# A change to a kernel

A Trainium2 kernel in raw Bass. Each change is traced through the code before it is run; then its result is given, and at the end why.

## The inputs

From the reference program:

~~~python
D_MODEL = 1024
BATCH = 1
SEQ = 512
DEPTH = 2
CTX_LEN = 256
GRID_W = 64
N_MIXERS = 3
EPS = 1e-6
ROPE_THETA = 10000.0
GLA_HEADS = 4
GLA_DK = D_MODEL // 2 // GLA_HEADS
GLA_DV = D_MODEL // GLA_HEADS
GLA_GATE_RANK = 16
GLA_TAU = 16.0
GLA_CHUNK = 64
DIFF_HD = 64
DIFF_HEADS = D_MODEL // (2 * DIFF_HD)
DIFF_QBLOCK = 128
SSD_DINNER = 2 * D_MODEL
SSD_HEADDIM = 64
SSD_HEADS = SSD_DINNER // SSD_HEADDIM
SSD_STATE = 128
SSD_GROUPS = 4
SSD_CONV = 5
SSD_CHUNK = 128
PEER_KEYS = 128
PEER_EXPERTS = PEER_KEYS * PEER_KEYS
PEER_HEADS = 8
PEER_DKEY = 256
PEER_TOPK = 16
PEER_CHUNK = 128
kernel_name = "hybrid_gla_diffattn_ssd_peer_dit"
~~~

The reference program's inputs, by name, type and shape:

~~~text
x: float32 [1, 512, 1024]
c: float32 [1, 1024]
ctx: float32 [1, 256, 1024]
c_ctx: float32 [1024]
norm1_g: float32 [2, 1024]
norm2_g: float32 [2, 1024]
w_mod: float32 [2, 1024, 6144]
b_mod: float32 [2, 6144]
peer_wq: float32 [2, 1024, 2048]
peer_subkeys: float32 [2, 2, 128, 128]
peer_u: float32 [2, 16384, 1024]
peer_v: float32 [2, 16384, 1024]
gla_w_in: float32 [1, 1024, 3104]
gla_w_alpha: float32 [1, 2, 16, 512]
gla_b_alpha: float32 [1, 2, 512]
gla_norm_g: float32 [1, 256]
gla_w_out: float32 [1, 1024, 1024]
diff_w_in: float32 [1, 1024, 3072]
diff_lambda: float32 [1, 4, 64]
diff_norm_g: float32 [1, 128]
diff_w_out: float32 [1, 1024, 1024]
ssd_w_in: float32 [0, 1024, 5184]
ssd_conv_w: float32 [0, 5, 3072]
ssd_conv_b: float32 [0, 3072]
ssd_dt_bias: float32 [0, 2, 32]
ssd_a_log: float32 [0, 2, 32]
ssd_d: float32 [0, 32]
ssd_norm_g: float32 [0, 2048]
ssd_w_out: float32 [0, 2048, 1024]
final_g: float32 [1024]
~~~

## The kernel

This version passes the check below. Parts that the changes do not touch are left out, as marked.

~~~python
import itertools
import math
from contextlib import ExitStack
import numpy as np
import concourse.bass as bass
from concourse import mybir
from concourse.alu_op_type import AluOpType as ALU
F32 = mybir.dt.float32
F32R = mybir.dt.float32r
U32 = mybir.dt.uint32
ACT = mybir.ActivationFunctionType
AX = mybir.AxisListType
ds = bass.ds
P = 128
D = 1024
C = D // P
NCTX = 256
NLAT = 512
T = NCTX + NLAT
# ... lines 20 to 22 left out
GLA_HEADS = 4
GLA_DV = D // GLA_HEADS
GLA_RANK = 16
GLA_TAU = 16.0
LEVELS = 7
TO_START, TO_END = LEVELS, LEVELS + 1
CHUNKS = T // P
# ... lines 30 to 32 left out
NMASK = 2 * LEVELS + 1
# ... lines 34 to 38 left out
KEYS = 128
# ... lines 40 to 44 left out
SPARSE_TILES = (3, 2)
GROUP = 2
QUAD = 4
TURN_UNITS = 2 * KEYS // QUAD
TURN_GLA, TURN_OUT = 8, (16, 12)
# ... lines 50 to 55 stand in the diff
PEER_ARENA = MIXER_ARENA - (U_SLOTS + V_SLOTS) * D - PART_ARENA - BEST
LOWEST = -3.0e38
def gla_range_sums():
    m = np.zeros((2, P, LEVELS + 2, P), np.float32)
    for t in range(P):
        for level in range(LEVELS):
# ... lines 62 to 74 left out
def gla_masks():
    m = np.zeros((P, NMASK, P), np.float32)
    for j in range(P):
        for i in range(P):
# ... lines 79 to 82 left out
            m[j, level if i > j else LEVELS + level, i] = 1
    return m.reshape(P, -1)
def rope_tables():
# ... lines 86 to 91 left out
    angle = np.tile(angle.T, (P // (HD // 2), 1)).astype(np.float64)
# ... lines 93 to 101 left out
class Chain:
# ... lines 103 to 110 left out
        at = self.base + self.n
        engine.wait_ge(self.sem, at if self.turn is None else self.turn * self.per + at)
    def done(self, engine, ins):
        self.inc(ins)
        self.wait(engine)
    def end(self, turns):
        assert self.n == self.per, self.n
        self.base += turns * self.per
        self.n, self.turn = 0, None
def build(nc, a, out):
    ctx = ExitStack()
    with ctx:
        def sem(name):
            return ctx.enter_context(nc.semaphore(name))
        def sb(name, width, dt=F32):
            return ctx.enter_context(nc.sbuf_tensor(name, [P, width], dt))
        B = Names()
        B.a, B.out = a, out
        held, kept, B.used = {}, {}, []
# ... lines 130 to 138 left out
        B.sem, B.kept = stage_sem, kept_sem
        B.u_in, B.v_in = ([sem(f"peer_{x}_row_in{s}") for s in range(n)] for x, n in (("u", U_SLOTS), ("v", V_SLOTS)))
        B.rows_before = 0
        B.u_rows = [nc.dram_tensor(f"u_rows{layer}", (KEYS * KEYS, D), F32, kind="Internal").ap() for layer in range(DEPTH)]
        B.ps = ctx.enter_context(nc.psum_tensor("ps", [P, 8, 512], F32))
        B.h = sb("hidden", C * T)[:, :].rearrange("p (c t) -> p c t", c=C)
        with nc.sbuf_tensor("mixer_in_parts", [P, C * T], F32R) as whole:
            B.x_r = whole[:, :].rearrange("p (c t) -> p c t", c=C)
        B.x = sb("mixer_in", C * T)[:, :].rearrange("p (c t) -> p c t", c=C)
        B.mod = sb("modulation", DEPTH * 6 * C * 2)[:, :].rearrange("p (l k c s) -> p l k c s", l=DEPTH, k=6, s=2)
        small = sb("small", 4 * C + C + 5 * 2)
        B.gains = small[:, 0:5 * C].rearrange("p (n c) -> p n c", n=5)
        B.mod_bias = sb("mod_bias", DEPTH * 6 * C)[:, :]
# ... lines 152 to 157 stand in the diff
            rows = whole[:, :].rearrange("p (s d) -> p s d", d=D)
            B.u_ring, B.v_ring = rows[:, 0:U_SLOTS, :], rows[:, U_SLOTS:, :]
        B.xr = sb("ffn_in_parts", 2 * C * T, F32R)[:, :].rearrange("p (s c t) -> p s c t", s=2, c=C)
        with nc.sbuf_tensor("spare_arena", [P, PART_ARENA], F32) as whole:
            B.spare_arena = whole
        B.part_arena = sb("part_arena", PART_ARENA, F32R)
        B.best = sb("best", BEST)
        with nc.sbuf_tensor("peer_part_arena", [P, PEER_ARENA], F32R) as whole:
            B.peer_arena_r = whole
        B.peer_arena = sb("peer_arena", PEER_ARENA)
        B.g_dram = nc.dram_tensor("gates", (T // TG, P, KEYS * TG), F32, kind="Internal").ap()
# ... lines 169 to 173 left out
        B.start_loads = [(B.h, a["hidden"]), (small[:, 0:5 * C], a["gains"])]
# ... lines 175 to 226 left out
class Arena:
    def __init__(self, ap):
        self.ap, self.at = ap, 0
    def take(self, width, dt=None):
        v = self.ap[:, self.at:self.at + width]
        self.at += width
        return v if dt is None else v.bitcast(dt)
class ModTiles:
    def __init__(self, B, arenas, name, first, per, at):
        self.B, self.first, self.per = B, first, per
# ... lines 237 to 240 left out
    def load(self, sp, n, slot):
        sp.wait_ge(self.used, n + 1)
        sp.dma_start(self.w[slot].rearrange("p m c n -> p m (c n)"),
                     self.B.a["w_mod"][ds(self.first + n * self.per, self.per)].rearrange("m p c n -> p m (c n)")
# ... lines 245 to 252 left out
    def add(self, dve, n, tiles):
        at = ds(self.first + n * tiles, tiles)
        dve.tensor_tensor(self.B.mod.rearrange("p l k c s -> p (l k c) s")[:, at, :], self.out[:, 0:tiles, :],
                          self.B.mod_bias[:, at].unsqueeze(2).to_broadcast([P, tiles, 2]), ALU.add).then_inc(self.added, 1)
class RowTurner:
    def __init__(self, B, first, count, inside, outside):
        self.first, self.count, self.inside, self.outside = first, count, inside, outside
# ... lines 260 to 264 left out
    def load(self, queue, n):
        s = n % len(self.inside)
        layer, at = divmod(self.first + n, TURN_UNITS)
# ... lines 268 to 286 left out
    def follow(self, queue, n):
        layer, at = divmod(self.first + n, TURN_UNITS)
# ... lines 289 to 300 left out
def modulation(B):
    QUADS = 2 * C // 4
    ar = Arena(B.mixer_arena)
# ... lines 304 to 307 left out
    cond_in, cond_ready, start_in, summed, moved, turned = (
        B.sem(x) for x in ("cond_in", "cond_ready", "start_in", "summed", "moved", "turn_turned"))
    w_in = [B.sem(f"tile_in{n}") for n in range(QUADS)]
    def sync(sp):
        sp.dma_start(raw, B.a["cond"]).then_inc(cond_in, 16)
        sp.dma_start(B.mod_bias, B.a["b_mod"]).then_inc(cond_in, 16)
        for n in range(QUADS):
            at = slice(4 * n, 4 * n + 4)
# ... lines 316 to 319 left out
        for to, at in B.start_loads:
            sp.dma_start(to, at).then_inc(start_in, 16)
        sp.wait_ge(start_in, 16 * len(B.start_loads))
    def tensor(pe):
        def turn(n):
            pe.wait_ge(moved, n + 1)
# ... lines 326 to 338 left out
    def scalar(act):
        act.wait_ge(cond_in, 48)
        act.activation(B.cond, raw, ACT.Silu).then_inc(cond_ready, 1)
        for n in range(QUADS):
            act.wait_ge(summed, n + 1)
            act.copy(across[:, 4 * n * P:(4 * n + 4) * P], B.ps[0:2, n, :]).then_inc(moved, 1)
# ... lines 345 to 350 left out
def norm(B, layer, gain, shift, scale, segs, split=0, ahead=None):
    dst = B.x
    ar = Arena(B.peer_arena if split else B.mixer_arena)
# ... lines 354 to 356 left out
    sq = [ar.take(T) for _ in range(2)]
    ms, r, tmp = ar.take(T), ar.take(T), ar.take(T)
    factor = ar.take(C * 2).rearrange("p (c s) -> p c s", s=2)
    used, squared, root, chain_s, scaled, shifted, high, low, row_mm, row_ev = (
        B.sem(x) for x in ("used", "squared", "root", "chain", "scaled", "shifted", "high", "low", "row_mm", "row_ev"))
    rows_at = t0 + n - split * P
    def scalar(act):
# ... lines 364 to 368 left out
        if shift is not None:
            for c in range(C):
# ... lines 371 to 375 left out
                if split:
                    act.wait_ge(shifted, c + 1)
                    act.copy(B.xr[:, 0, c, t0:t0 + n], dst[:, c, t0:t0 + n]).then_inc(high, 1)
# ... lines 379 to 395 left out
    def vector(dve):
# ... lines 397 to 408 left out
        for c in range(C):
            for (s0, m, which) in segs:
                ins = dve.scalar_tensor_tensor(out=dst[:, c, s0:s0 + m], in0=B.h[:, c, s0:s0 + m],
# ... lines 412 to 414 left out
        if split:
            for c in range(C):
                dve.wait_ge(high, c + 1)
                dve.tensor_tensor(B.xr[:, 1, c, t0:t0 + n], dst[:, c, t0:t0 + n],
                                  B.xr[:, 0, c, t0:t0 + n].bitcast(F32), ALU.subtract).then_inc(low, 1)
                dve.wait_ge(low, c + 1)
# ... lines 421 to 423 left out
    def refined_reciprocal(dve, chain, r, ms, tmp):
        chain.wait(dve)
        chain.done(dve, dve.reciprocal(r, r))
        chain.done(dve, dve.tensor_tensor(tmp, r, r, ALU.mult))
        chain.done(dve, dve.tensor_tensor(tmp, tmp, ms, ALU.mult))
        chain.done(dve, dve.tensor_scalar(tmp, tmp, -0.5, 1.5, ALU.mult, ALU.add))
        chain.done(dve, dve.tensor_tensor(r, r, tmp, ALU.mult))
    def sync(sp):
        if ahead:
            ahead(sp)
    return {"sync": sync, "scalar": scalar, "tensor": tensor, "vector": vector}
def gla(B, project_ahead):
    H, DV2 = GLA_HEADS, GLA_DV // P
    ar = Arena(B.mixer_arena)
# ... lines 438 to 447 stand in the diff
    la = [ar.take(2 * CHUNKS * P) for _ in range(2)]
    dec = ar.take((2 * LEVELS + 2) * P)
    dec_f, dec_b = dec[:, 0:(LEVELS + 2) * P], dec[:, (LEVELS + 2) * P:]
    masked, pT = ar.take(NMASK * P), ar.take(P)
    dec_e = [ar.take(2 * P) for _ in range(2)]
    q_f, k_d, k_t = ar.take(P), ar.take(P), ar.take(P)
    q_b = ar.take(T)
    s_f = [ar.take(GLA_DV) for _ in range(2)]
    s_b = ar.take(CHUNKS * GLA_DV).rearrange("p (n v) -> p n v", n=CHUNKS)
    o = ar.take(DV2 * T).rearrange("p (v t) -> p v t", v=DV2)
    sq = masked[:, 0:DV2 * T].rearrange("p (v t) -> p v t", v=DV2)
    ms, r, tmp = dec[:, 0:T], dec[:, T:2 * T], masked[:, 0:T]
    ngain = ar.take(DV2)
    LOW = 2 * GLA_RANK + 1
    ps = B.ps
    MOD = 4 * C // H
    BESIDE = [range(MOD * s // CHUNKS, MOD * (s + 1) // CHUNKS) for s in range(CHUNKS)]
    mod = ModTiles(B, (ar, ar), "mod", 2 * C, 1, ps[:, 7, 0:2 * MOD])
# ... lines 466 to 476 stand in the diff
    Q, K, G0, G1, V, Z = range(6)
    UNITS = [(K, CTX), (Z, (1, 0)), (Q, CTX), (Z, (1, 1)), (G0, CTX), (Z, (0, 0)), (G1, CTX), (Z, (0, 1)),
             (K, LAT), (Q, LAT), (G0, LAT), (G1, LAT), (V, 0), (V, 1), (V, 2)]
    NU = len(UNITS)
    NZ = sum(what == Z for what, _ in UNITS)
    NP = NU - NZ
    LAST_QKG = max(u for u, (what, _) in enumerate(UNITS) if what < V)
    QK_DONE = 1 + max(n for n, (what, _) in enumerate(x for x in UNITS if x[0] != Z) if what in (Q, K))
    IN_BACKWARD = [(0, 1), (2, 3), (4, 5), (6, 7), (8,), ()]
    IN_FORWARD = [9, 10, 11, 12, 13, 14]
    def place(h, u):
        kind = UNITS[u][0] == Z
        return (NZ if kind else NP) * h + sum((what == Z) == kind for what, _ in UNITS[:u + 1])
    def unit_bank(par, u):
        return (4, 6)[(NU * par + u) % 2]
# ... lines 492 to 497 stand in the diff
                       [rows_in[:, 4 * D + s * D:5 * D + s * D] for s in range(2)])
    hidden_in = B.sem("hidden_in")
    def heads(engine, head):
        for h in range(H):
            head(h, h % 2, h == 0, h == H - 1)
# ... lines 503 to 508 left out
    def ahead(sp):
# ... lines 510 to 514 left out
        sp.dma_start(sums[0], B.a["range_sums"][0]).then_inc(const_in, 16)
        sp.dma_start(sums[1], B.a["range_sums"][1]).then_inc(const_in, 16)
# ... lines 517 to 553 left out
    def tensor(pe):
        def products(h, what, part, bank):
            if what == Z:
                d, j = part
                return [(ps[:, bank, n * P:n * P + P], lo[0:LOW, (3 * j + n) * P:(3 * j + n + 1) * P],
                         walpha[0:LOW, d, ds(h * P, P)], True, True) for n in range(3)]
            if what == V:
                return [(ps[:, bank, n * GLA_DV:n * GLA_DV + GLA_DV], B.x[:, c, (2 * part + n) * P:(2 * part + n + 1) * P],
                         wv[:, c, :], c == 0, c == C - 1) for n in range(2) for c in range(C)]
            s0, m, _ = part
            return [(ps[:, bank, 0:m], wqkg[:, c, what * P:what * P + P], B.x[:, c, s0:s0 + m], c == 0, c == C - 1)
                    for c in range(C)]
        def unit(h, par, u, pieces=(0, 1)):
# ... lines 567 to 569 left out
            if 0 in pieces:
                if u >= 2:
                    pe.wait_ge(la_ok if UNITS[u - 2][0] == Z else u_ev, place(h, u - 2))
                elif not isinstance(h, int) or h > 0:
                    pe.wait_ge(la_ok if UNITS[NU - 2 + u][0] == Z else u_ev, place(h - 1, NU - 2 + u))
                if what != Z:
                    pe.wait_ge(wv_in if what == V else w_in, 16 * h + 16)
                for out, left, right, start, stop in todo[:cut]:
                    pe.matmul(out, left, right, start=start, stop=stop)
            if 1 in pieces:
                for out, left, right, start, stop in todo[cut:]:
                    mm = pe.matmul(out, left, right, start=start, stop=stop)
                mm.then_inc(u_mm, 1)
        def mean_square(h):
            pe.wait_ge(sq_ok, h + 1)
            for n, (s0, m, _) in enumerate((CTX, LAT)):
                for v2 in range(DV2):
                    mm = pe.matmul(ps[:, 2 + n, 0:m], B.ones[:, :], sq[:, v2, s0:s0 + m], start=v2 == 0, stop=v2 == DV2 - 1)
            mm.then_inc(ms_mm, 1)
        def head(h, par, first, last):
            def edge_sums(s):
                c = BACKWARD[s]
# ... lines 592 to 603 stand in the diff
                c = BACKWARD[s]
                if s < NB:
                    edge_sums(s + 1)
                if not last:
                    for u in IN_BACKWARD[s]:
                        unit(h + 1, 1 - par, u)
                if s == 0:
                    pe.wait_ge(u_ev, NP * h + NP)
                    if not first:
                        pe.wait_ge(o_ev, CHUNKS * h)
# ... lines 614 to 619 left out
                if s < NB:
                    pe.wait_ge(kt_ok, NB * h + s + 1)
                    pe.matmul(ps[:, 5, P:P + GLA_DV], k_t, v[par][:, c, :], start=True, stop=True).then_inc(st_mm, 1)
            pe.wait_ge(st_ok, NB * h + NB)
            pe.wait_ge(eb_ok, CHUNKS * h + CHUNKS)
            if not first:
                pe.wait_ge(ms_ok, h)
            level_sums(0)
            pe.wait_ge(mod.added, h + 1)
            for c in FORWARD:
# ... lines 630 to 637 left out
                for n in range(2 * LEVELS):
                    if n == LEVELS:
                        pe.wait_ge(rb_ok, CHUNKS * h + c + 1)
                    at = n if n < LEVELS else n + 2
                    both = dec[:, at * P:at * P + P]
                    mm = pe.matmul(ps[:, n // 4, n % 4 * P:n % 4 * P + P], both, both, start=True, stop=True)
                mm.then_inc(sc_mm, 1)
                if c < CHUNKS - 1:
                    pe.wait_ge(fkt_ok, (CHUNKS - 1) * h + c + 1)
                    pe.matmul(ps[:, 5, P:P + GLA_DV], k_t, v[par][:, c, :], start=True, stop=True).then_inc(fst_mm, 1)
# ... lines 648 to 653 left out
                if c:
                    pe.wait_ge(fst_ok, (CHUNKS - 1) * h + c)
                    pe.wait_ge(o_ev, CHUNKS * h + c)
                for n in range(DV2):
                    half = slice(n * P, n * P + P)
                    more = [(v[par][:, c, half], pT)]
                    if c:
                        more.append((s_f[c % 2][:, half], q_f))
                    if c != BACKWARD[0]:
                        more.append((s_b[:, c, half], q_b[:, c * P:c * P + P]))
                    for m, (left, right) in enumerate(more):
# ... lines 665 to 670 stand in the diff
        mm.then_inc(lo_mm, 1)
        pe.sem_inc(mod.used, 2)
        pe.wait_ge(lo_ev, 1)
        for u in range(NU):
            unit(0, 0, u)
        heads(pe, head)
        mean_square(H - 1)
    def scalar(act):
        def unit(h, par, u):
            what, part = UNITS[u]
            bank = unit_bank(par, u)
            act.wait_ge(u_mm, NU * h + u + 1)
            if what == Z:
                to = la[par][:, half_chunks(part)]
                n = place(h, u) * 2
                act.activation(to, ps[:, bank, 0:3 * P], ACT.Abs).then_inc(z_chain, 1)
# ... lines 687 to 690 left out
            elif what == V:
                act.copy(v[par][:, 2 * part:2 * part + 2, :].rearrange("p n v -> p (n v)"), ps[:, bank, :]).then_inc(u_ev, 1)
            elif what in (Q, K):
                s0, m, _ = part
                act.mul((q, k)[what][par][:, s0:s0 + m], ps[:, bank, 0:m], scale if what == Q else 1.0).then_inc(u_ev, 1)
            else:
                s0, m, _ = part
                act.sem_inc(passed, 1)
                act.copy(oT[:, ds(DV2 * h + what - G0, 1), s0:s0 + m].squeeze(1), ps[:, bank, 0:m]).then_inc(u_ev, 1)
        def root(h):
            act.wait_ge(ms_ok, h + 1)
            act.activation(r, ms, ACT.Sqrt).then_inc(root_ok, 1)
        def silu(h):
# ... lines 704 to 706 left out
            act.activation(g, g, ACT.Silu).then_inc(silu_ok, 1)
        def head(h, par, first, last):
            def edge_decays(s):
                act.wait_ge(eb_mm, CHUNKS * h + s + 1)
# ... lines 711 to 713 left out
            def level_decays(c):
                act.wait_ge(ex_mm, CHUNKS * h + c + 1)
                if c:
                    act.wait_ge(fst_ok, (CHUNKS - 1) * h + c)
                elif not first:
                    act.wait_ge(head_ok, h)
                flat = ps[:, 0:4, :].rearrange("p b n -> p (b n)")
# ... lines 721 to 726 stand in the diff
                    edge_decays(s + 1)
                    act.wait_ge(kt_mm, NB * h + s + 1)
                    act.copy(k_t, ps[:, 5, 0:P]).then_inc(kt_ok, 1)
                if not last:
                    for u in IN_BACKWARD[s]:
                        unit(h + 1, 1 - par, u)
                if not first and s == 0:
                    root(h - 1)
                if not first and s == 1:
                    silu(h - 1)
            level_decays(0)
            for c in FORWARD:
                if c < CHUNKS - 1:
                    act.wait_ge(fkt_mm, (CHUNKS - 1) * h + c + 1)
                    act.copy(k_t, ps[:, 5, 0:P]).then_inc(fkt_ok, 1)
                if not last:
# ... lines 743 to 748 stand in the diff
            act.activation(sq, o, ACT.Square).then_inc(sq_ok, 1)
        act.wait_ge(lo_mm, 1)
        for n, (s0, m, _) in enumerate((CTX, LAT)):
            ins = act.copy(lo[0:LOW - 1, s0:s0 + m], ps[0:LOW - 1, n, 0:m])
# ... lines 753 to 758 left out
    def vector(dve):
        chain = Chain(dve_chain)
        def log_gates(h, par, u):
            dve.wait_ge(z_act, place(h, u))
            to = la[par][:, half_chunks(UNITS[u][1])]
            dve.scalar_tensor_tensor(out=to, in0=ps[:, unit_bank(par, u), 0:3 * P], scalar=0.0, in1=to,
                                     op0=ALU.min, op1=ALU.subtract).then_inc(la_ok, 1)
        def finish(h):
            chain.loop(h, 7)
            dve.wait_ge(ms_mm, h + 1)
            dve.tensor_scalar(ms[:, 0:NCTX], ps[:, 2, 0:NCTX], 1.0 / GLA_DV, EPS, ALU.mult, ALU.add)
            dve.tensor_scalar(ms[:, NCTX:], ps[:, 3, :], 1.0 / GLA_DV, EPS, ALU.mult, ALU.add).then_inc(ms_ok, 1)
            yield
            dve.wait_ge(root_ok, h + 1)
            chain.done(dve, dve.reciprocal(r, r))
            yield
            chain.done(dve, dve.tensor_tensor(tmp, r, r, ALU.mult))
            chain.done(dve, dve.tensor_tensor(tmp, tmp, ms, ALU.mult))
            yield
            chain.done(dve, dve.tensor_scalar(tmp, tmp, -0.5, 1.5, ALU.mult, ALU.add))
            chain.done(dve, dve.tensor_tensor(r, r, tmp, ALU.mult))
# ... lines 780 to 784 left out
            yield
            dve.wait_ge(silu_ok, h + 1)
            g = oT[:, ds(DV2 * h, DV2), :]
            dve.tensor_tensor(g, o, g, ALU.mult).then_inc(head_ok, 1)
            assert chain.n == chain.per
# ... lines 790 to 796 stand in the diff
                e = dec_e[s % 2]
                dve.wait_ge(eb_ok, CHUNKS * h + s + 1)
                dve.tensor_tensor(q_b[:, c * P:c * P + P], q[par][:, c * P:c * P + P], e[:, 0:P], ALU.mult)
                if s < NB:
                    if s:
# ... lines 802 to 805 left out
                if s < NB:
                    dve.wait_ge(st_mm, NB * h + s + 1)
                    to = s_b[:, BACKWARD[s + 1], :]
                    if s == 0:
                        dve.tensor_copy(to, ps[:, 5, P:P + GLA_DV]).then_inc(st_ok, 1)
                    else:
                        dve.wait_ge(st_ok, NB * h + s)
                        dve.scalar_tensor_tensor(out=to, in0=s_b[:, c, :], scalar=e[:, 0:1],
                                                 in1=ps[:, 5, P:P + GLA_DV], op0=ALU.mult, op1=ALU.add).then_inc(st_ok, 1)
# ... lines 815 to 823 left out
            for c in FORWARD:
                here = slice(c * P, c * P + P)
# ... lines 826 to 829 left out
                for n in range(LEVELS):
# ... lines 831 to 833 left out
                if c:
                    dve.wait_ge(o_mm, CHUNKS * h + c)
# ... lines 836 to 840 left out
                if c < CHUNKS - 1:
                    dve.wait_ge(fst_mm, (CHUNKS - 1) * h + c + 1)
                    to = s_f[(c + 1) % 2]
                    if c == 0:
                        dve.tensor_copy(to, ps[:, 5, P:P + GLA_DV]).then_inc(fst_ok, 1)
                    else:
                        dve.wait_ge(fst_ok, (CHUNKS - 1) * h + c)
                        dve.scalar_tensor_tensor(out=to, in0=s_f[c % 2], scalar=dec_f[:, TO_START * P + P - 1:TO_START * P + P],
# ... lines 849 to 855 stand in the diff
                turner.turn(dve, place(0, u) - 1)
        for n in range(NZ, BEFORE):
            turner.turn(dve, n)
        heads(dve, head)
        for _ in finish(H - 1):
            pass
    def gpsimd(pool):
        def head(h, par, first, last):
            pool.wait_ge(u_ev, NP * h + QK_DONE)
            for c in FORWARD:
                here = slice(c * P, c * P + P)
                pool.wait_ge(ex_ok, 2 * CHUNKS * h + 2 * c + 2)
                for n in range(LEVELS):
                    at = dec_b[:, n * P:n * P + P]
                    pool.tensor_tensor(block(at, n, 0), block(q[par][:, here], n, 0), block(at, n, 0), ALU.mult)
                    ins = pool.tensor_tensor(block(at, n, 1), block(k[par][:, here], n, 1), block(at, n, 1), ALU.mult)
# ... lines 872 to 874 left out
def project_out(B, w_dram, t_first, layer, segs):
    ar = Arena(B.mixer_arena)
    mixed = ar.take(C * T).rearrange("p (c t) -> p c t", c=C)
# ... lines 878 to 906 left out
    def vector(dve):
        dve.sem_inc(added, 2)
        for n in range(C):
# ... lines 910 to 912 left out
            for (s0, m, which) in segs:
                h = B.h[:, n, s0:s0 + m]
                ins = dve.scalar_tensor_tensor(out=h, in0=B.ps[:, 2 * (n % 2) + which, 0:m],
# ... lines 916 to 918 left out
def attention(B, project_ahead):
    H, QT, KT = DIFF_HEADS, NLAT // P, T // P
    ar = Arena(B.mixer_arena)
    mixed = ar.take(C * T).rearrange("p (c t) -> p c t", c=C)
# ... lines 923 to 925 left out
    q, k = ([ar.take(n) for _ in range(2)] for n in (NLAT, T))
    v = [ar.take(T).rearrange("p (n v) -> p n v", n=KT) for _ in range(2)]
    p = [[ar.take(T) for _ in range(2)] for _ in range(2)]
# ... lines 929 to 932 left out
    ps = B.ps
    names = ("const_in", "w_in0", "w_in1", "u_mm", "u_ev", "turn_mm", "turn_read", "cos_chain", "qk_ok", "s_mm", "max_ok",
             "exp_ok", "p_ok", "at_mm", "at_ev", "o_mm", "o_ev", "o_used", "sq_ok", "ms_mm", "ms_ok", "root_ok",
             "lam_a", "lam_b", "lam_chain", "soft_chain", "finish_chain")
    (const_in, w_in0, w_in1, u_mm, u_ev, turn_mm, turn_read, cos_chain, qk_ok, s_mm, max_ok,
     exp_ok, p_ok, at_mm, at_ev, o_mm, o_ev, o_used, sq_ok, ms_mm, ms_ok, root_ok,
# ... lines 939 to 942 left out
    BANK = (7, 6, 7, 6, 6, 7, 6)
# ... lines 944 to 950 left out
    UNITS = [range(5 * h, 5 * h + 5) for h in range(H)]
    assert turner.count == sum(len(x) for x in UNITS)
# ... lines 953 to 964 left out
        for to, name in ((cos, "cos"), (sin, "sin"), (swap, "swap"), (lam_in, "diff_lambda"), (ngain, "diff_norm_g")):
# ... lines 966 to 984 left out
    def tensor(pe):
        def unit(n, par, u):
            bank = BANK[u]
            if u in (Q, KL) and not (isinstance(n, int) and n == 0):
                if isinstance(n, int) and n == 1:
                    pe.wait_ge(u_ev, NP)
                elif u == Q:
                    pe.wait_ge(o_ev, n - 1)
                else:
                    pe.wait_ge(ms_ok, n - 1)
            if u in (TURN_Q, TURN_K):
                z = u - TURN_Q
                pe.wait_ge(u_ev, NP * n + z + 1)
                pe.matmul(ps[:, bank, :], swap, raw[z], start=True, stop=True).then_inc(turn_mm, 1)
# ... lines 999 to 1006 left out
            if u in (V0, V1):
                for t in range(4) if u == V0 else range(4, KT):
                    for c in range(C):
                        mm = pe.matmul(ps[:, bank, t % 4 * P:t % 4 * P + P], B.x[:, c, t * P:t * P + P],
                                       w[par][:, c, 2 * P:3 * P], start=c == 0, stop=c == C - 1)
            else:
                col, s0, m = {Q: (0, NCTX, NLAT), KL: (P, NCTX, NLAT), KC: (P, 0, NCTX)}[u]
                for c in range(C):
                    mm = pe.matmul(ps[:, bank, 0:m], w[par][:, c, col:col + P], B.x[:, c, s0:s0 + m],
                                   start=c == 0, stop=c == C - 1)
            mm.then_inc(u_mm, 1)
        def mean_square(h):
            pe.wait_ge(sq_ok, h + 1)
            pe.matmul(ps[:, 6, :], B.ones[:, :], sq, start=True, stop=True).then_inc(ms_mm, 1)
        def head(h, par, first, last):
# ... lines 1022 to 1029 left out
            if not first:
                pe.wait_ge(exp_ok, 2 * QT * h)
            scores(0)
            if not first:
                mean_square(h - 1)
            for t in range(QT):
# ... lines 1036 to 1045 left out
                if t or not first:
# ... lines 1047 to 1055 left out
            if last:
                pe.wait_ge(o_ev, h)
                pe.wait_ge(ms_ok, h)
# ... lines 1059 to 1062 left out
            mm.then_inc(o_mm, 1)
# ... lines 1064 to 1067 left out
    def scalar(act):
        def unit(n, par, u):
# ... lines 1070 to 1076 left out
            act.copy(to, ps[:, BANK[u], 0:NLAT if u in (Q, KL, V0) else NCTX]).then_inc(u_ev, 1)
        def root(h):
            act.wait_ge(ms_ok, h + 1)
            act.activation(r, ms, ACT.Sqrt).then_inc(root_ok, 1)
        def head(h, par, first, last):
            def exps(t):
                if t >= 2 or not first:
# ... lines 1084 to 1090 left out
            if not first:
                root(h - 1)
            for t in range(QT):
# ... lines 1094 to 1102 left out
                act.copy(aT[:, 0:4, t * P:t * P + P], ps[:, 4, :].rearrange("p (n k) -> p n k", n=4))
                act.copy(aT[:, 4:6, t * P:t * P + P], ps[:, 5, 0:2 * P].rearrange("p (n k) -> p n k", n=2)).then_inc(at_ev, 1)
# ... lines 1105 to 1107 left out
            act.wait_ge(o_mm, h + 1)
            if not first:
                act.wait_ge(o_used, h)
            act.copy(o, ps[:, 7, :]).then_inc(o_ev, 1)
            act.wait_ge(o_ev, h + 1)
            act.activation(sq, o, ACT.Square).then_inc(sq_ok, 1)
# ... lines 1114 to 1118 left out
    def vector(dve):
# ... lines 1120 to 1131 left out
        def finish(h):
            fin.loop(h, 5)
            dve.wait_ge(ms_mm, h + 1)
            dve.tensor_scalar(ms, ps[:, 6, :], 1.0 / (2 * HD), EPS, ALU.mult, ALU.add).then_inc(ms_ok, 1)
            yield
            dve.wait_ge(root_ok, h + 1)
            fin.done(dve, dve.reciprocal(r, r))
            yield
            fin.done(dve, dve.tensor_tensor(tmp, r, r, ALU.mult))
            fin.done(dve, dve.tensor_tensor(tmp, tmp, ms, ALU.mult))
            yield
            fin.done(dve, dve.tensor_scalar(tmp, tmp, -0.5, 1.5, ALU.mult, ALU.add))
            fin.done(dve, dve.tensor_tensor(r, r, tmp, ALU.mult))
# ... lines 1145 to 1147 left out
            assert fin.n == fin.per
            fin.n = 0
        def head(h, par, first, last):
            beside = iter(()) if first else finish(h - 1)
            soft.loop(h, 5 * QT)
            def maxima(t):
                for m in range(2):
                    st = stat[t % 2][m]
                    dve.wait_ge(s_mm, 2 * QT * h + 2 * t + m + 1)
                    soft.done(dve, dve.tensor_reduce(st[:, 0:1], ps[:, 2 * m:2 * m + 2, 0:384], AX.XY, ALU.max))
# ... lines 1158 to 1160 left out
            for t in range(QT):
# ... lines 1162 to 1164 left out
                soft.done(dve, dve.reciprocal(s1[:, 3:4], s1[:, 2:3]))
                soft.done(dve, dve.tensor_scalar(p[t % 2][1], p[t % 2][1], s1[:, 3:4], lam[:, 4:5], ALU.mult, ALU.mult))
# ... lines 1167 to 1176 left out
            assert soft.n == soft.per
            soft.n = 0
        dve.wait_ge(const_in, 5 * 16)
        for n in range(2):
            at = 2 * n * HD
            lam_steps.done(dve, dve.tensor_tensor(tmp[:, 0:HD], lam_in[:, at:at + HD], lam_in[:, at + HD:at + 2 * HD], ALU.mult))
            lam_steps.done(dve, dve.tensor_reduce(lam[:, n:n + 1], tmp[:, 0:HD], AX.X, ALU.add))
        dve.sem_inc(lam_a, 1)
        dve.wait_ge(lam_b, 1)
        lam_steps.done(dve, dve.tensor_tensor(lam[:, 4:5], lam[:, 3:4], lam[:, 2:3], ALU.subtract))
        lam_steps.done(dve, dve.tensor_scalar(lam[:, 4:5], lam[:, 4:5], -LAMBDA_INIT, None, ALU.add))
        lam_steps.done(dve, dve.tensor_scalar(ngain, ngain, 1.0 - LAMBDA_INIT, None, ALU.mult))
        prologue(unit)
        heads(dve, head)
        for _ in finish(H - 1):
# ... lines 1192 to 1196 left out
def kept_best(B):
    ar = Arena(B.peer_arena)
    ar.at = PEER_ARENA - 4 * PAIRS
    return [[ar.take(PAIRS, dt).rearrange("p (h k) -> p h k", h=HEADS) for _ in range(2)] for dt in (None, U32)]
def pairs_that_may_win(a, b, to):
    c, n = list(to.shape[:-1]), len(to.shape) - 1
    at = (slice(None),) * n
    return [(to[at + (slice(0, 16),)], a[at + (slice(0, 1),)].to_broadcast(c + [TOPK]), b),
            (to[at + (slice(16, 72),)].rearrange("p (r k) -> p r k" if n == 1 else "p h (r k) -> p h r k", r=7),
             a[at + (slice(1, 8),)].unsqueeze(n + 1).to_broadcast(c + [7, 8]),
             b[at + (slice(0, 8),)].unsqueeze(n).to_broadcast(c + [7, 8])),
            (to[at + (slice(72, 80),)], a[at + (slice(8, 16),)], b[at + (slice(0, 1),)].to_broadcast(c + [8]))]
def product_keys(B, layer, segs):
# ... lines 1210 to 1212 left out
    ar, parts = Arena(B.peer_arena), Arena(B.part_arena)
    w_raw = [ar.take(C * P) for _ in range(2)]
    keys = ar.take(2 * P).rearrange("p (z k) -> p z k", z=2)
    w = [parts.take(2 * C * P).rearrange("p (s c n) -> p s c n", s=2, c=C) for _ in range(2)]
    q = [ar.take(T) for _ in range(2)]
# ... lines 1218 to 1224 left out
    ps = B.ps
# ... lines 1226 to 1243 left out
    def tensor(pe):
        def project(j, z):
            pe.wait_ge(w_split, j + 3)
            pe.wait_ge(q_ev, j + 1)
            for (s0, m, which) in segs:
                todo = [(c, a, b) for c in range(C) for a, b in PASSES]
                for at, (c, a, b) in enumerate(todo):
# ... lines 1251 to 1271 left out
    def scalar(act):
        act.sem_inc(q_ev, 2)
        def split_w(j, z):
            act.wait_ge(w_in[z], 8 * j - 8 * z + 16 + w_before)
            act.wait_ge(q_mm, j + 1)
            act.copy(w[z][:, 0].rearrange("p c n -> p (c n)"), w_raw[z]).then_inc(w_high, 1)
        def take(j, z):
            act.wait_ge(s_ev, j + 1)
            act.wait_ge(q_mm, j + 3)
            for (s0, m, which) in segs:
                ins = act.copy(q[z][:, s0 - t0:s0 - t0 + m], ps[:, Q_BANK[z] + which, 0:m])
            ins.then_inc(q_ev, 1)
# ... lines 1284 to 1291 left out
    def gpsimd(pool):
        pool.sem_inc(w_split, 2)
        with pool.Fori(0, HEADS) as i:
            for z in range(2):
                pool.wait_ge(w_high, 2 * i + z + 1)
                pool.tensor_tensor(w[z][:, 1].rearrange("p c n -> p (c n)"), w_raw[z],
                                   w[z][:, 0].rearrange("p c n -> p (c n)").bitcast(F32), ALU.subtract).then_inc(w_split, 1)
    def vector(dve):
        chain = Chain(chain_s)
        dve.sem_inc(s_ev, 2)
        with dve.Fori(0, HEADS) as i:
            chain.loop(i, 2 * (5 * tiles + 2) + 10 * len(ahead_tiles))
            for z in range(2):
                dve.wait_ge(s_mm, 2 * i + z + 1)
                scores = [ps[:, 2 + 2 * z + t // 4, t % 4 * P:t % 4 * P + P] for t in range(tiles)]
                first = [found[:, t, 0:8] for t in range(tiles)]
                last = [found[:, t, 8:16] for t in range(tiles)]
                settle(dve)
                for t in range(tiles):
                    chain.inc(dve.max(first[t], scores[t]))
                chain.wait(dve)
                settle(dve)
                for t in range(tiles):
                    chain.inc(dve.max_index(found_i[:, t, 0:8], first[t], scores[t]))
                    chain.inc(dve.match_replace(rest[:, t, :], first[t], scores[t], LOWEST))
# ... lines 1317 to 1328 left out
            if ahead_tiles:
                settle(dve)
                low, high = ([x[:, 8 * half:8 * half + 8] for x in won] for half in range(2))
                low_j, high_j = ([x[:, 8 * half:8 * half + 8] for x in won_j] for half in range(2))
                for x, tile in enumerate(ahead_tiles):
# ... lines 1334 to 1338 left out
                for x in range(len(ahead_tiles)):
                    chain.inc(dve.max(low[x], cand[x][0]))
                chain.wait(dve)
                settle(dve)
                for x in range(len(ahead_tiles)):
                    chain.inc(dve.max_index(low_j[x], low[x], cand[x][0]))
                    chain.inc(dve.match_replace(cand[x][1], low[x], cand[x][0], LOWEST))
                chain.wait(dve)
                settle(dve)
                for x in range(len(ahead_tiles)):
                    chain.inc(dve.max(high[x], cand[x][1]))
                chain.wait(dve)
                settle(dve)
                for x in range(len(ahead_tiles)):
                    chain.inc(dve.max_index(high_j[x], high[x], cand[x][1]))
# ... lines 1354 to 1360 left out
def peer(B, layer, segs):
# ... lines 1362 to 1367 left out
    LOTS, PER_TILE = P // LOT, PAIRS // GROUP
# ... lines 1369 to 1372 left out
    u_ring, v_ring, ps = B.u_ring, B.v_ring, B.ps
    ar, spare = Arena(B.peer_arena), Arena(B.spare_arena)
# ... lines 1375 to 1389 left out
    at = ar.at
# ... lines 1391 to 1394 left out
    mod = ModTiles(B, (ar, Arena(y_tok[1])), "mod", 6 * C, 1, ps[:, 5, 0:2 * MOD]) if layer == 0 else None
    ar.at = at
# ... lines 1397 to 1401 left out
    parts = Arena(B.peer_arena_r)
    parts.at = ar.at
    u_high = [parts.take(C * P).rearrange("p (c i) -> p c i", c=C) for _ in range(2)]
    parts.at = at
    u_low = [parts.take(C * P).rearrange("p (c i) -> p c i", c=C) for _ in range(BUFS)]
# ... lines 1407 to 1421 left out
    u_row_in, v_row_in, before = B.u_in, B.v_in, B.rows_before
# ... lines 1423 to 1439 left out
    def back_at(s):
        if s == ns - 1:
            return range(0)
        first = 2 if s == 0 else next(j for j in range(KEYS) if (s + 1) * PER_TILE in groups_of(j)) + 3
        return range(first, first + 2)
# ... lines 1445 to 1474 left out
    def gpsimd(pool):
        for k in range(steps):
# ... lines 1477 to 1479 left out
            elif k == PAIRS // 2:
# ... lines 1481 to 1492 left out
    def tensor(pe):
# ... lines 1494 to 1516 left out
        def scores(j):
# ... lines 1518 to 1520 left out
            todo = [(c, left, right) for c in range(C) for left, right in PASSES]
            for at, (c, left, right) in enumerate(todo):
                mm = pe.matmul(ps[:, 6, 0:dense_tok], left[j % len(left)][:, c, :], right[:, c, :],
# ... lines 1524 to 1533 left out
        def back(n, rows, first):
            if n >= 2:
                pe.wait_ge(added, 4 * first + C * (n - 1))
            for c in range(C):
                bank = (6, 0)[n % 2] + c // 4
# ... lines 1539 to 1583 left out
    def scalar(act):
# ... lines 1585 to 1604 left out
        def take(n):
            lots = TG // LOT
            to, at = out[n // lots % 2], n % lots * LOT
            if n % lots == 0 and n // lots >= 2:
                act.wait_ge(g_out[n // lots % 2], 16 * (n // lots // 2))
            for half in range(2):
                act.wait_ge(g_mm, 2 * n + half + 1)
                act.copy(to[:, :, at + 4 * half:at + 4 * half + 4].rearrange("p j t -> p t j"),
                         ps[:, half, :].rearrange("p (t j) -> p t j", t=4)).then_inc(g_ev, 1)
        def round_u(j):
# ... lines 1615 to 1617 left out
            act.copy(u_high[j % 2], u[j % BUFS]).then_inc(u_rounded, 1)
# ... lines 1619 to 1638 left out
        act.copy(x_high, x_dense).then_inc(x_split, 1)
# ... lines 1640 to 1643 left out
        act.copy(y_tok[0], ps[:, 2:4, :].rearrange("p b n -> p (b n)")).then_inc(s0_ev, 1)
# ... lines 1645 to 1654 left out
        for n in range(nd):
            act.copy(y_dense[n], ps[:, 2 * n:2 * n + 2, :].rearrange("p b n -> p (b n)")).then_inc(y_ev, 1)
    def vector(dve):
# ... lines 1658 to 1741 left out
        def choose(n):
# ... lines 1743 to 1747 left out
            parts = 2 if n == 0 else 1
# ... lines 1749 to 1769 left out
        def spread(a):
            s, m = divmod(GROUP * a, PAIRS)
            cols = slice(m, m + GROUP)
            dve.wait_ge(gelu_ok, a + 1)
            dve.tensor_tensor(share[s % 2][:, cols], act_out[s % 2][:, cols], weight[s][:, cols], ALU.mult).then_inc(share_ok, 1)
# ... lines 1775 to 1797 left out
        def split_u(j):
            dve.wait_ge(u_rounded, j + 1)
            dve.tensor_tensor(u_low[j % BUFS], u[j % BUFS], u_high[j % 2].bitcast(F32), ALU.subtract).then_inc(u_split, 1)
# ... lines 1801 to 1807 left out
        for _ in choose(0):
            pass
        ahead = 0
        for piece, _ in enumerate(choose(1)):
# ... lines 1812 to 1837 left out
        dve.tensor_tensor(x_low, x_dense, x_high.bitcast(F32), ALU.subtract).then_inc(x_split, 1)
# ... lines 1839 to 1921 left out
~~~

## The check

Each version is built for the chip and then run in the instruction-level simulator with its race detector on. The run must end, and the outputs must be finite and agree with the reference within bounds. A version can fail by a data race, a semaphore race, a deadlock, NaN or inf, wrong values, a read of memory that it has not written, or a refusal by the build. The simulator fills memory that was never written with NaN and refuses most reads of bytes that still belong to an earlier tile.

## Change 1, to the kernel above

~~~diff
--- before.py
+++ after.py
@@ -50,6 +50,7 @@
 OUT_SLOTS = 4
 TG = 32
 MIXER_ARENA = 40288
+GLA_PARTS_AT, GLA_PARTS = C * T + C * 4 * P + C * GLA_DV, 2 * (LEVELS + 2) * P + 8 * P
 PART_ARENA = 4 * D
 KEYS_AHEAD = 2 * C * P + 2 * P
 BEST = T // P * 2 * HEADS * TOPK * 2
@@ -152,6 +153,9 @@
         B.cond = sb("cond", 2 * C)[:, :].rearrange("p (c s) -> p c s", s=2)
         B.ident = sb("identity", P)
         B.ones = sb("ones", P)
+        with nc.sbuf_tensor("mixer_weights", [P, GLA_PARTS_AT], F32), \
+                nc.sbuf_tensor("range_parts", [P, GLA_PARTS], F32R) as whole:
+            B.gla_parts = whole
         with nc.sbuf_tensor("mixer_arena", [P, MIXER_ARENA], F32) as whole:
             B.mixer_arena = whole
         with nc.sbuf_tensor("expert_rows", [P, (U_SLOTS + V_SLOTS) * D], F32) as whole:
@@ -438,10 +442,15 @@
     oT = ar.take(C * T).rearrange("p (c t) -> p c t", c=C)
     wqkg = ar.take(C * 512).rearrange("p (c n) -> p c n", c=C)
     wv = ar.take(C * GLA_DV).rearrange("p (c n) -> p c n", c=C)
+    assert ar.at == GLA_PARTS_AT
+    parts = Arena(B.gla_parts)
+    sums = [ar.take((LEVELS + 2) * P) for _ in range(2)]
+    sums_r = [parts.take((LEVELS + 2) * P) for _ in range(2)]
+    ar.take(8 * P)
+    la_high, la_low = ([parts.take(2 * P).rearrange("p (d n) -> p d n", d=2) for _ in range(2)] for _ in range(2))
     wlo = ar.take(C * 2 * GLA_RANK).rearrange("p (c n) -> p c n", c=C)
     lo = ar.take(T)
     walpha = ar.take(2 * 512).rearrange("p (d n) -> p d n", d=2)
-    sums = [ar.take((LEVELS + 2) * P) for _ in range(2)]
     masks = ar.take(NMASK * P)
     q, k = ([ar.take(T) for _ in range(2)] for _ in range(2))
     v = [ar.take(CHUNKS * GLA_DV).rearrange("p (n v) -> p n v", n=CHUNKS) for _ in range(2)]
@@ -466,11 +475,13 @@
     names = ("const_in", "w_in", "wv_in", "lo_mm", "lo_ev", "u_mm", "u_ev", "z_chain", "z_act", "la_ok", "passed",
              "eb_mm", "eb_ok", "kd_ok", "kt_mm", "kt_ok", "st_mm", "st_ok",
              "ex_mm", "ex_ok", "rf_ok", "rb_ok", "sc_mm", "sc_read", "pt_ok", "fkt_mm", "fkt_ok", "fst_mm", "fst_ok",
-             "o_mm", "o_ev", "sq_ok", "ms_mm", "ms_ok", "root_ok", "silu_ok", "head_ok", "dve_chain")
+             "o_mm", "o_ev", "sq_ok", "ms_mm", "ms_ok", "root_ok", "silu_ok", "head_ok", "dve_chain",
+             "moved", "high", "low")
     (const_in, w_in, wv_in, lo_mm, lo_ev, u_mm, u_ev, z_chain, z_act, la_ok, passed,
      eb_mm, eb_ok, kd_ok, kt_mm, kt_ok, st_mm, st_ok,
      ex_mm, ex_ok, rf_ok, rb_ok, sc_mm, sc_read, pt_ok, fkt_mm, fkt_ok, fst_mm, fst_ok,
-     o_mm, o_ev, sq_ok, ms_mm, ms_ok, root_ok, silu_ok, head_ok, dve_chain) = (
+     o_mm, o_ev, sq_ok, ms_mm, ms_ok, root_ok, silu_ok, head_ok, dve_chain,
+     sums_moved, la_high_ok, la_low_ok) = (
         B.kept("gla_" + x) if x in ("const_in", "w_in", "wv_in") else B.sem(x) for x in names)
     NB = len(BACKWARD) - 1
     scale = P ** -0.5
@@ -492,6 +503,8 @@
     def half_chunks(part):
         d, j = part
         return slice((d * CHUNKS + j * 3) * P, (d * CHUNKS + j * 3 + 3) * P)
+    def gates_of(par, c):
+        return la[par].rearrange("p (d n) -> p d n", d=2)[:, :, c * P:c * P + P]
     rows_in = B.h.rearrange("p c t -> p (c t)")
     BEFORE, UNITS_OF_HEAD = TURN_GLA, 2 * CHUNKS + 1
     turner = RowTurner(B, 0, BEFORE + UNITS_OF_HEAD * H, [rows_in[:, s * 2 * D:s * 2 * D + 2 * D] for s in range(2)],
@@ -592,12 +605,15 @@
                 pe.matmul(ps[:, s % 2, 0:2 * P], la[par][:, (CHUNKS + c) * P:(CHUNKS + c + 1) * P],
                           sums[1][:, LEVELS * P:], start=True, stop=True).then_inc(eb_mm, 1)
             def level_sums(c):
-                left, right = la[par][:, c * P:c * P + P], la[par][:, (CHUNKS + c) * P:(CHUNKS + c + 1) * P]
-                pe.matmul(ps[:, 0, :], left, sums[0][:, 0:512], start=True, stop=True)
-                pe.matmul(ps[:, 1, :], left, sums[0][:, 512:1024], start=True, stop=True)
-                pe.matmul(ps[:, 2, 0:P], left, sums[0][:, 1024:1152], start=True, stop=True)
-                pe.matmul(ps[:, 2, P:512], right, sums[1][:, 0:384], start=True, stop=True)
-                pe.matmul(ps[:, 3, :], right, sums[1][:, 384:896], start=True, stop=True).then_inc(ex_mm, 1)
+                pe.wait_ge(la_low_ok, CHUNKS * h + c + 1)
+                both = (la_high[c % 2], la_low[c % 2])
+                for bank, cols, d, at, done in ((0, slice(0, 512), 0, 0, False), (1, slice(0, 512), 0, 512, False),
+                                                (2, slice(0, P), 0, 1024, False), (2, slice(P, 512), 1, 0, False),
+                                                (3, slice(0, 512), 1, 384, True)):
+                    for n, left in enumerate(both):
+                        mm = pe.matmul(ps[:, bank, cols], left[:, d, :], sums_r[d][:, at:at + cols.stop - cols.start],
+                                       start=n == 0, stop=n == 1)
+                mm.then_inc(ex_mm, 1)
             pe.wait_ge(la_ok, NZ * h + NZ)
             edge_sums(0)
             for s in range(CHUNKS):
@@ -665,6 +681,7 @@
                         mm = pe.matmul(ps[:, 7, half], left, right, start=m == 0, stop=m == len(more) - 1)
                 mm.then_inc(o_mm, 1)
         pe.wait_ge(const_in, 7 * 16)
+        pe.wait_ge(sums_moved, 2)
         for n, (s0, m, _) in enumerate((CTX, LAT)):
             for c in range(C):
                 mm = pe.matmul(ps[0:LOW - 1, n, 0:m], wlo[:, c, :], B.x[:, c, s0:s0 + m], start=c == 0, stop=c == C - 1)
@@ -721,6 +738,15 @@
                 cut = (LEVELS + 2) * P
                 act.activation(dec_f, flat[:, 0:cut], ACT.Exp, scale=1.0 / GLA_TAU).then_inc(ex_ok, 1)
                 act.activation(dec_b, flat[:, cut:], ACT.Exp, scale=1.0 / GLA_TAU).then_inc(ex_ok, 1)
+            def round_gates(c):
+                if c >= 2:
+                    act.wait_ge(ex_mm, CHUNKS * h + c - 1)
+                elif not first:
+                    act.wait_ge(ex_mm, CHUNKS * h - 1 + c)
+                act.copy(la_high[c % 2], gates_of(par, c)).then_inc(la_high_ok, 1)
+            act.wait_ge(la_ok, NZ * h + NZ)
+            for c in range(2):
+                round_gates(c)
             edge_decays(0)
             for s in range(CHUNKS):
                 if s < NB:
@@ -743,6 +769,8 @@
                     unit(h + 1, 1 - par, IN_FORWARD[c])
                 if c < CHUNKS - 1:
                     level_decays(c + 1)
+                if c < CHUNKS - 2:
+                    round_gates(c + 2)
                 act.wait_ge(o_mm, CHUNKS * h + c + 1)
                 act.copy(o[:, :, c * P:c * P + P], ps[:, 7, 0:GLA_DV].rearrange("p (v t) -> p v t", v=DV2)).then_inc(o_ev, 1)
             act.wait_ge(o_ev, CHUNKS * h + CHUNKS)
@@ -790,7 +818,12 @@
             chain.n = 0
         def head(h, par, first, last):
             beside = iter(()) if first else finish(h - 1)
+            def split_gates(c):
+                dve.wait_ge(la_high_ok, CHUNKS * h + c + 1)
+                dve.tensor_tensor(la_low[c % 2], gates_of(par, c), la_high[c % 2].bitcast(F32), ALU.subtract).then_inc(la_low_ok, 1)
             dve.wait_ge(u_ev, NP * h + QK_DONE)
+            for c in range(2):
+                split_gates(c)
             if not first:
                 dve.wait_ge(o_mm, CHUNKS * h)
             for s, c in enumerate(BACKWARD):
@@ -849,7 +882,11 @@
                                                  in1=ps[:, 5, P:P + GLA_DV], op0=ALU.mult, op1=ALU.add).then_inc(fst_ok, 1)
                 dve.wait_ge(sc_read, CHUNKS * h + c + 1)
                 dve.tensor_reduce(pT, masked.rearrange("p (n i) -> p i n", n=NMASK), AX.X, ALU.add).then_inc(pt_ok, 1)
+                if c < CHUNKS - 2:
+                    split_gates(c + 2)
         dve.wait_ge(const_in, 7 * 16)
+        for d in range(2):
+            dve.tensor_copy(sums_r[d], sums[d]).then_inc(sums_moved, 1)
         for u in range(NU):
             if UNITS[u][0] == Z:
                 log_gates(0, 0, u)
~~~

### Trace

1. The hunks, in order.
- Constants: `GLA_PARTS_AT`, `GLA_PARTS`.
- `build`: an F32R view `B.gla_parts` placed behind a dummy `mixer_weights`, both released before `mixer_arena` is allocated.
- `gla` arena: `sums` moves up, 8*P words are added for `la_high`/`la_low`, and `sums_r` is new.
- Names: three semaphores, "moved", "high", "low".
- `gates_of`: a view of `la[par]`.
- PE `level_sums`: five fp32 matmuls become ten F32R ones in banks 0 to 3, with a wait on `la_low_ok`.
- PE prologue: a wait on `sums_moved` of 2.
- ACT: `round_gates`, for chunks 0 and 1 at head start, then c+2 in the forward loop.
- DVE: `split_gates` on the same schedule, and two copies in the prologue.

2. Do the two views agree on addresses? C*T = 6144, C*4*P = 4096, C*GLA_DV = 2048, so `GLA_PARTS_AT` is 12288. In `gla`, `oT`, `wqkg` and `wv` take 6144 + 4096 + 2048 = 12288, so the assert holds. The parts view takes 2*1152 = 2304 for `sums_r`, then 4*256 = 1024, giving 3328 = `GLA_PARTS`. The fp32 arena takes 2304 for `sums` and then `ar.take(8 * P)`. Thus `sums_r[d]` lies exactly on `sums[d]`, and the four gate buffers lie in the reserved 1024 words, which no other fp32 take gets. The scoped allocation starts where `mixer_arena` starts.

3. Does the arena still fit? Running total in words: 12288; sums 14592; gates 15616; wlo 256 gives 15872; lo 16640; walpha 17664; masks 1920 gives 19584; q, k 22656; v 25728; la 28800; dec 2048 gives 30848; masked 32768; pT 32896; dec_e 33408; q_f, k_d, k_t 33792; q_b 34560; s_f 35072; s_b 36608; o 38144; ngain 38146. `ModTiles` with per = 1 and two slots of C*P = 1024 reaches 40194, against 40288. That leaves 94 words, or 376 bytes; its take lines are left out, and the printed slot shape supports 1024 each. No tensor in `build` grows, so the SBUF total is unchanged.

4. Is the in-place copy sound? `dve.tensor_copy(sums_r[d], sums[d])` comes after `dve.wait_ge(const_in, 7 * 16)`. The Trainium skill, on the 2×_2P mode, warns about an output that partially overlaps its input. Here each element's source and destination coincide, so neither port overwrites an unread element of the other. PE waits on `sums_moved` of 2 before its first matmul, so `edge_sums`, which reads `sums[1]` in fp32, and `level_sums` both see settled bytes. The builder in `gla_range_sums` is left out in part; range indicators of 0 and 1 would be unchanged by rounding.

5. Are the shapes right? `gates_of(par, c)` views 1536 columns as 2 by 768 and takes c*P. Direction 1 starts at 768 + c*P = (CHUNKS + c)*P, the old `right`. The moving slices are 0:512, 512:1024, 1024:1152 for d = 0, and 0:384, 384:896 for d = 1, as before. Both operands are F32R, written by a converting ACT copy, DVE subtract or DVE copy. `norm` already uses the ACT copy and the DVE subtract.

6. Could accumulation groups disturb each other? Bank 2 holds two groups, columns 0:128 and 128:512. The loop issues high with start, then low with stop, before the next group's start. The skill's PSUM page says a start clears the bits of the whole bank and not its data, so the closed first group keeps its sum. Bits in its columns matter no more. Banks 0, 1 and 3 have one group each.

7. Who orders the gate slots in head 0? ACT waits `la_ok` of 4 and writes high[0], high[1] (`la_high_ok` 1, 2). DVE waits 1 and 2 and writes low[0], low[1] (`la_low_ok` 1, 2). PE `level_sums(0)` waits 1 and `level_sums(1)` waits 2. `round_gates(2)` rewrites high[0] after `ex_mm` >= 1, so `level_sums(0)` has finished; that matmul had waited `la_low_ok` 1, so DVE's read of high[0] is also over. `split_gates(2)` waits `la_high_ok` 3 and inherits the same order for low[0]. For c = 5, ACT waits `ex_mm` >= 4, which is `level_sums(3)`, the last user of slot 1.

8. And across heads? In head 1, c = 0 waits `ex_mm` >= 5, which covers `level_sums(4)`; c = 1 waits >= 6, which covers `level_sums(5)`. Head 3 uses 17 and 18, the same pattern. Each head adds six to both new counters, matching `CHUNKS * h + c + 1`. Each has a single incrementing engine.

9. The new readers of `la[par]`: can the next Abs overwrite it first? Writes into the same parity come from units issued by PE in head h+1. PE gets there only after `level_sums(5)` of head h has passed `la_low_ok` 6h+6, so DVE's last split is complete. ACT then waits `u_mm` of such a unit. ACT's own reads finish before that split, through `la_high_ok`. The write side is closed.

10. Is a cycle possible at head start? ACT needs `la_ok` 4h+4, which DVE gave in its prologue or in the previous backward loop. It also needs `ex_mm` up to 6h, already met by the previous `level_decays(5)`. DVE waits for these rounds at its own head start, while ACT may still be finishing head h-1. Its `o_mm` of 6h needs the last `pt_ok`, which DVE issued before leaving that head. No loop appears.

11. And in the forward loop? At the end of c = 0, DVE waits `la_high_ok` 3. ACT reaches `round_gates(2)` after `level_decays(1)`, which needs `ex_mm` 2 and `fst_ok` 1. DVE has already issued that `fst_ok` and the `pt_ok`, and `sc_read` 1 has been waited for. `level_sums(1)` needs only `la_low_ok` 2. PE's `level_sums(2)` needs `la_low_ok` 3, from a split that does not depend on it. DVE needs the decays of c+1 for its next chunk anyway, so the wait is only slightly earlier. For c = 3, `round_gates(5)` is the last; c = 4 and 5 skip on both engines.

12. Can the moved regions meet other stages? `sums` now sits at 12288, and `wlo`, `walpha`, `masks` moved up. These are DMA targets of `ahead`, running beside `norm`, whose scratch is 3856 words. From arena start it ends below 6144; lines 354 to 356 are left out. `project_ahead` writes its own weights during `gla`. Up to 12288 they would fall on `wqkg` and `wv`; beyond that they could meet `sums` or the gate parts, and these lines are left out. That remains the main unseen risk.

13. Do the semaphore names clash? "moved", "high", "low" occur in `modulation` and `norm`, which are separate stages. They are not in the existing `gla` list. Reusing the names asks for few or no new semaphores.

14. Precision: high plus low restores nearly the full fp32 gate, and both are summed in fp32 PSUM. The exponent is scaled by 1/16, so the loss is small.

15. Weighing: no printed line shows a fault. The riskiest new access is ACT rewriting `la_high[c % 2]`; it is closed by `act.wait_ge(ex_mm, CHUNKS * h + c - 1)` together with PE's `la_low_ok` wait. The forecast is a pass, with residual risk in the unseen prefetch placement (a race) and the thin arena margin.

Verdict before the run: it passes the check (chance of passing: 84 in 100).

### Result

The version read memory that it had not written, or went out of bounds.

~~~text
RuntimeError: Attempt to read data for sbuf tensor mixer_arena (id: 17) accessed memory that's potentially conflicting with
  - range_parts (line 157, 
~~~

## Trying a fix

The message, cut after "line 157, ", says that a read through `mixer_arena` (id 17) met bytes that now belong to `range_parts`, allocated at line 157. The prologue's `dve.tensor_copy(sums_r[d], sums[d])` rewrites all 1152 columns through `range_parts`. PE passes `sums_moved` and then, in `edge_sums(0)`, reads `sums[1][:, LEVELS * P:]`, columns 896 to 1151, through `mixer_arena`. The change's in-place copy set this off: its order is sound, but the bytes have a new owner. The repair has to read these columns through their owner, still as fp32 beside the fp32 `la`. A bitcast of `sums_r[1]` does so; a second fp32 copy would not fit in the arena's likely 94 spare words. No other printed read shares the slip: each copy reads `sums[d]` before its own write, and `split_gates` reads `la_high` through `range_parts`.

~~~diff
--- before.py
+++ after.py
@@ -604,5 +604,5 @@
                 c = BACKWARD[s]
                 pe.matmul(ps[:, s % 2, 0:2 * P], la[par][:, (CHUNKS + c) * P:(CHUNKS + c + 1) * P],
-                          sums[1][:, LEVELS * P:], start=True, stop=True).then_inc(eb_mm, 1)
+                          sums_r[1][:, LEVELS * P:].bitcast(F32), start=True, stop=True).then_inc(eb_mm, 1)
             def level_sums(c):
                 pe.wait_ge(la_low_ok, CHUNKS * h + c + 1)
~~~

After the copy, every printed read of these bytes goes through `range_parts`, and `sums_moved` still orders the copy before PE. Both operands of the edge matmul stay fp32; the sums are likely 0 and 1, which rounding keeps. No space, semaphore or count changes. The risk left is a second fault behind the first: weights that `project_ahead` likely loads during the last head may reach past word 12288, where `sums_r` now lies. Chance of passing: 70 in 100.

The patched version passed the check.

The run confirms that reading columns 896 to 1151 through `sums_r[1]` removes the refusal; the patched version was not run on a chip. The PE reads the same address as fp32 as before, so the patch only quiets the check, and gives up nothing. The forecast's `project_ahead` overlap was a guess at left-out lines. Untested: copying only `sums[1][:, 0:LEVELS * P]`, since `level_sums` stops at column 896.

## Why change 1 failed

The check's own rule decides: most reads are refused while their bytes still belong to another tile, and this read was. Before the change they were last written as `mixer_arena`, by `sp.dma_start(sums[1], B.a["range_sums"][1])`.

This points to checker only: `sums_moved` orders the copy before the PE's read, and rounding would leave 0 and 1 alone. That the sums hold only those is inferred from left-out lines. A chip was not run.

The trace in hindsight. Step 4 went wrong. It says that "`edge_sums`, which reads `sums[1]` in fp32, and `level_sums` both see settled bytes". It checked the order and the values but assumed that either name may read them. Step 2 had already shown that "`sums_r[d]` lies exactly on `sums[d]`"; setting that beside the unchanged context line `sums[1][:, LEVELS * P:]` gives the failure.

Step 5 reviewed the operands of `level_sums` only, which did move to `sums_r`, so the one reader left on the old name got no legality check. Step 15's "no printed line shows a fault" is therefore false: the copy and the old-name read are both printed in the diff. Step 15 also chose the rewriting of `la_high[c % 2]` as the riskiest access, although those slots are written and read only through the parts view.

The arena total of 40194 words in step 3, with the two `ModTiles` slots of 1024 words from left-out lines taken as given, and the `ex_mm` counts 5, 6, 17 and 18 in step 8 recount correctly. The prefetch that step 12 called "the main unseen risk" brought no failure in the run of the patched version, which left every address and semaphore wait as it was.

To carry over. When a change writes bytes through a second tensor name that lies on them, in place or not, list every later reader of those bytes, unchanged lines included, and check that each uses the name that wrote last. Order and equal values do not satisfy this simulator's ownership rule.
